# A change to a kernel

A Trainium2 kernel in raw Bass. Each change is traced through the code before it is run; then its result is given, and at the end why.

## The inputs

From the reference program:

~~~python
D_MODEL = 1024
BATCH = 1
SEQ = 2048
DEPTH = 1
CHUNK = 64
GM_BLOCK = 128
GM_HEADS = 4
GM_HEAD_DIM = 128
GM_DIM = GM_HEADS * GM_HEAD_DIM
HG_HEADS = 4
HG_DK = 128
HG_DV = 128
HG_FDIM = HG_HEADS * HG_DK
HG_IDIM = HG_HEADS * HG_DV
N_BRANCH = 2
D_FF = 2816
CONV_W = 3
EPS = 1e-6
TINY = 1e-30
LB_MAX = 0.999
IN_SIZES = (GM_DIM, GM_DIM, HG_FDIM, HG_FDIM, HG_IDIM, HG_IDIM, N_BRANCH * D_MODEL)
IN_COLS = 2 * GM_DIM + 2 * HG_FDIM + 2 * HG_IDIM + N_BRANCH * D_MODEL
kernel_name = "hybrid_gmlp_hgrn2_convffn_trunk"
_drawn_inputs = setup_inputs
def setup_inputs(seed: int = 0) -> dict:
    key = jax.random.key(seed)
    ks = jax.random.split(key, 20)
    f32 = jnp.float32
    def nrm(k, shape, scale):
        return jax.random.normal(k, shape, f32) * scale
    return {
        "x": nrm(ks[0], (BATCH, SEQ, D_MODEL), 1.0),
        "mix_norm": 1.0 + nrm(ks[1], (DEPTH, D_MODEL), 0.05),
        "w_in": nrm(ks[2], (DEPTH, D_MODEL, IN_COLS), D_MODEL ** -0.5),
        "gm_ln_g": 1.0 + nrm(ks[3], (DEPTH, GM_DIM), 0.05),
        "gm_ln_b": nrm(ks[4], (DEPTH, GM_DIM), 0.02),
        "gm_ws": nrm(ks[5], (DEPTH, GM_HEADS, GM_BLOCK, GM_BLOCK), GM_BLOCK ** -0.5),
        "gm_bs": 1.0 + nrm(ks[6], (DEPTH, GM_HEADS, GM_BLOCK), 0.1),
        "hg_lb_logits": nrm(ks[7], (DEPTH, HG_FDIM), 0.5),
        "hg_norm_g": 1.0 + nrm(ks[8], (DEPTH, HG_DV), 0.05),
        "w_br_gm": nrm(ks[9], (DEPTH, GM_DIM, D_MODEL), GM_DIM ** -0.5),
        "w_br_hg": nrm(ks[10], (DEPTH, HG_IDIM, D_MODEL), HG_IDIM ** -0.5),
        "w_out": nrm(ks[11], (DEPTH, D_MODEL, D_MODEL), D_MODEL ** -0.5),
        "ffn_norm": 1.0 + nrm(ks[12], (DEPTH, D_MODEL), 0.05),
        "w_up": nrm(ks[13], (DEPTH, D_MODEL, 2 * D_FF), D_MODEL ** -0.5),
        "conv_w": nrm(ks[14], (DEPTH, CONV_W, 2 * D_FF), CONV_W ** -0.5),
        "conv_b": nrm(ks[15], (DEPTH, 2 * D_FF), 0.02),
        "w_down": nrm(ks[16], (DEPTH, D_FF, D_MODEL), D_FF ** -0.5),
        "final_norm": 1.0 + nrm(ks[17], (D_MODEL,), 0.05),
    }
def setup_inputs(seed=0):
    import zlib
    import numpy as np
    out = dict(_drawn_inputs(seed))
    spreads = {}
    factors = {'gm_ln_g': 4.112,
     'gm_ln_b': 8.0,
     'hg_norm_g': 3.474,
     'conv_b': 4.232,
     'gm_bs': 2.955,
     'ffn_norm': 2.711}
    for name, (base, spread) in spreads.items():
        noise = np.random.default_rng([zlib.crc32(name.encode()), seed]).standard_normal(out[name].shape)
        drawn = base * np.exp(spread * noise) if base else spread * noise
        out[name] = __import__('jax').numpy.asarray(drawn.astype(out[name].dtype))
    for name, factor in factors.items():
        out[name] = (out[name] * factor).astype(out[name].dtype)
    return out
~~~

## The kernel

This version passes the check below. Parts that the changes do not touch are left out, as marked.

~~~python
import concourse.bass as bass
from concourse import mybir
F32 = mybir.dt.float32
F32R = mybir.dt.float32r
U32 = mybir.dt.uint32
ACT = mybir.ActivationFunctionType
ALU = mybir.AluOpType
P = 128
D = 1024
SEQ = 2048
TT = 512
NT = SEQ // TT
NC = TT // P
KD = D // P
NH = 4
FF = 2816
KF = FF // P
EPS = 1e-6
TINY = 1e-30
# ... lines 20 to 26 stand in the diff
U_OUT = U_MIX + 2 * KD
U_UP = U_OUT + KD
U_DOWN = U_UP + 2 * KF
UNITS = U_DOWN + 3 * KD
DOWN_SPLIT = [0, 8, 15, KF]
V_BANKS = (2, 3, 0, 1)
B_TOK = 1
B_HEAD = B_TOK + 1
B_MIX = B_HEAD + 3 * NH
# ... lines 36 to 39 left out
C_MIXN, C_FFNN, C_FINN = 0, KD, 2 * KD
# ... lines 41 to 45 left out
N_PAR = C_CB + 2 * KF
# ... lines 47 to 76 left out
def spread(ap, s):
    return ap.unsqueeze(len(ap.shape)).broadcast_to(list(ap.shape) + [s])
def build(nc, x_t, w_units, par, masks_in, ident_in, gm_wt, ln_b, gm_bs, out):
# ... lines 80 to 90 left out
        at = top[0]
# ... lines 92 to 94 left out
    UNIT = KD * P * 4
    at_ring = room(3 * 2 * UNIT)
    w_both = [place(f"w_both{i}", [P, 2, KD, P], F32R, at_ring + 2 * i * UNIT) for i in range(3)]
    w_hi, w_lo = ([w[:, n, :, :] for w in w_both] for n in range(2))
    raw = [place(f"raw{i}", [P, KD, P], F32, at_ring + (4 + i) * UNIT) for i in range(2)]
# ... lines 100 to 102 left out
    x_in = place("x_in", [P, KD, TT], F32, at_lo)
# ... lines 104 to 111 left out
    params = place("params", [P, N_PAR])
    lower = place("lower", [P, 4, NH])
    masks = place("masks", [P, NC * P + len(LEVELS) * NC * P // 2], U32)
# ... lines 115 to 119 left out
    gm_w = place("gm_w", [P, NH, P])
# ... lines 121 to 140 left out
    k_first = {s: place(f"k_first{s}", [P, TT // 2], F32, y_at + 3 * BLK + n * BLK // 2)
               for n, s in enumerate(LEVELS) if s > 1}
    q_both = place("q_both", [P, NC, P + P // 2], F32, y_at + 9 * BLK)
    q0, q_right1 = q_both[:, :, 0:P], q_both[:, :, P:P + P // 2]
    q_right = {s: place(f"qr{s}", [P, TT // 2], F32, y_at + 10 * BLK + n * BLK // 2)
               for n, s in enumerate(LEVELS) if s > 1}
    t_at = y_at + 14 * BLK
    total = {}
    for s in LEVELS + [P]:
# ... lines 150 to 169 left out
    sig_f, sig_nf, sig_q, sig_og = (temp(n, i) for i, n in enumerate(("sig_f", "sig_nf", "sig_q", "sig_og")))
# ... lines 171 to 188 left out
    lnb_row, bs_row = temp("lnb_row", 0), temp("bs_row", 2)
# ... lines 190 to 197 left out
    par_in, consts_in, masks_here, res_in, out_sent = sem("par_in"), sem("consts_in"), sem("masks_here"), sem("res_in"), sem("out_sent")
# ... lines 199 to 201 left out
    half_unit_in, half_hi_made = sem("half_unit_in"), sem("half_hi_made")
    back_made, sums_back = sem("back_made"), sem("sums_back")
    hx_hi_made, hx_lo_made, rms_spread = sem("hx_hi_made"), sem("hx_lo_made"), sem("rms_spread")
    raw_in = [sem("raw_in0"), sem("raw_in1")]
    hi_out = [sem("hi_out0"), sem("hi_out1")]
    lo_out = [sem("lo_out0"), sem("lo_out1")]
    both_in = [sem("both_in0"), sem("both_in1"), sem("both_in2")]
    hi_made, lo_made, unit_done = sem("hi_made"), sem("lo_made"), sem("unit_done")
    evac = [sem("evac0"), sem("evac1")]
    N_CONST = 16 * 3
# ... lines 212 to 215 left out
    for s in LEVELS:
        names += [f"kc{s}" if s > 1 else "kr2", f"kl{2 * s}", f"t{2 * s}"]
    for s in LEVELS:
# ... lines 219 to 252 left out
    pro_dve, pro_act, pro_pe, pro_pool = sem("pro_dve"), sem("pro_act"), sem("pro_pe"), sem("pro_pool")
    def par_col(c, n=1):
        return params[:, c:c + n]
    def par_dyn(c, i):
        return params[:, bass.ds(c + i, 1)]
    mask_of, at = {0: masks[:, 0:TT]}, TT
    for s in LEVELS:
        mask_of[s] = masks[:, at:at + TT // 2]
        at += TT // 2
    level_masks, level_masks_in = (m.rearrange("p (n a q) -> p n a q", a=2, q=P)
                                   for m in (masks[:, TT:], masks_in[:, TT:]))
    N_MASKS = 16 * (2 + 2 * len(LEVELS))
    level_place = {64: (5, 0), 32: (5, 1), 16: (6, 0), 8: (6, 1), 4: (7, 0), 2: (7, 1)}
    def level_out(s):
        b, half = level_place[s]
        return bank[b][:, half * TT // 2:(half + 1) * TT // 2]
    w_split = nc.dram_tensor("w_split", (UNITS, P, 2, KD, P), F32R, kind="Internal").ap()
    def slot_of(t, u):
        return u % 2 if t == 0 else (t * UNITS + u - UNITS + 2) % 3
    def turn_of(t, u):
# ... lines 273 to 279 stand in the diff
    block.__enter__()
    @block.sync
# ... lines 282 to 287 stand in the diff
            sp.wait_ge(hi_made, u + 1)
            sp.dma_start(w_split[u, :, 0, :, :].bitcast(F32), w_hi[s].bitcast(F32)).then_inc(hi_out[s], 16)
            sp.wait_ge(lo_made, u + 1)
# ... lines 291 to 300 stand in the diff
                for out_of in (hi_out, lo_out):
                    sp.wait_ge(out_of[s], 16 * (UNITS // 2))
            if t == 1:
                for out_of in (hi_out, lo_out):
                    sp.wait_ge(out_of[u % 2], 16 * (u // 2 + 1))
            sp.dma_start(w_both[s][:, :, :, :].bitcast(F32), w_split[u].bitcast(F32)).then_inc(both_in[s], 16)
        def load_x(tile, c):
            here = x_next_in[c // (KD // 2)] if tile else x_first_in[c]
            sp.dma_start(x_in[:, c, :], x_t[tile, :, c, :]).then_inc(here, 16)
        def load_res(t, c):
            if c == 0:
                sp.wait_ge(*mix_dve.at("a1", t * (KD // 2) + 1))
            sp.dma_start(res[:, c, :], x_t[t, :, c, :]).then_inc(res_in, 16)
# ... lines 314 to 321 stand in the diff
        load_raw(1)
# ... lines 323 to 330 stand in the diff
                    for c in range(2 * (u - 7), 2 * (u - 7) + 2):
                        send(t - 1, c)
                if t == 0 and U_MIX + 10 <= u < U_MIX + 10 + KD // 2:
                    for c in range(2 * (u - U_MIX - 10), 2 * (u - U_MIX - 10) + 2):
                        load_res(t, c)
                if t and U_MIX + 12 <= u < U_MIX + 12 + KD:
                    load_res(t, u - U_MIX - 12)
                if t + 1 < NT and U_DOWN + 3 <= u < U_DOWN + 7:
                    if u == U_DOWN + 3:
                        sp.wait_ge(unit_done, t * UNITS + U_DOWN)
                    for c in range(2 * (u - U_DOWN - 3), 2 * (u - U_DOWN - 3) + 2):
# ... lines 342 to 356 stand in the diff
            for c in range(KD):
                sp.wait_ge(last_out, n * KD + c + 1)
                sp.dma_start(out[NT, :, c, tokens_of[n]], res[:, c, tokens_of[n]]).then_inc(out_sent, 16)
        sp.wait_ge(out_sent, 16 * (NT + 1) * KD)
    @block.gpsimd
# ... lines 362 to 383 stand in the diff
        def unit_behind(t, u, i=0):
            u += i
            act.wait_ge(unit_done, t * UNITS + u + 1)
            if t or u + 2 >= UNITS:
                return
            slot = u % 2
            act.wait_ge(raw_in[slot], 16 * (u // 2 + 2))
            act.wait_ge(hi_out[slot], 16 * (u // 2 + 1))
            act.activation(w_hi[slot], raw[slot][:, :, :], ACT.Copy).then_inc(hi_made, 1)
        def pre_square(turn, c):
# ... lines 394 to 397 left out
            act.activation(h_f32[c % 2][:, :], x_in[:, c, :], ACT.Square).then_inc(*pre_act.did("sq"))
        def norm_rms(turn):
            if turn == 0:
                act.wait_ge(first_ssq, 1)
                act.activation(tok_n[:, 0, :], bank[5][:, 0:NC + 2], ACT.Sqrt, bias=eps[:, 0:1],
                               scale=1.0 / D).then_inc(*norm_act.did("rms"))
                return
            act.wait_ge(*norm_pe.at("spread", turn))
            act.activation(rms_next[:, :], bank[7][:, :], ACT.Sqrt, bias=eps[:, 0:1],
                           scale=1.0 / D).then_inc(*norm_act.did("rms"))
        def norm_hi(turn, a, b):
# ... lines 409 to 416 stand in the diff
            act.sem_inc(evac[j], 1)
        def first_hi(c):
            act.wait_ge(x_first_in[c], 16)
            act.activation(hx_hi[:, c, :], x_in[:, c, :], ACT.Copy, scale=par_col(C_MIXN + c)).then_inc(hx_hi_made, 1)
        def first_weights(j):
            act.wait_ge(raw_in[j], 16)
            act.activation(w_hi[j], raw[j][:, :, :], ACT.Copy).then_inc(hi_made, 1)
        first_hi(0)
        act.wait_ge(half_unit_in, 16)
        act.activation(w_hi[0][:, 0:NC, :], raw[0][:, 0:NC, :], ACT.Copy).then_inc(half_hi_made, 1)
        act.wait_ge(raw_in[0], 16)
        act.activation(w_hi[0][:, NC:KD, :], raw[0][:, NC:KD, :], ACT.Copy).then_inc(hi_made, 1)
# ... lines 429 to 442 left out
        for t in range(0, NT):
# ... lines 444 to 480 left out
            for h in range(0, NH):
# ... lines 482 to 486 left out
                unit_behind(t, U_HEAD, u)
                act.activation(sig_f[:, :], bank[0][:, :], ACT.Sigmoid).then_inc(*head_act.did("sig_f"))
                act.activation(sig_nf[:, :], bank[0][:, :], ACT.Sigmoid, scale=-1.0).then_inc(evac[0], 1)
                unit_behind(t, U_HEAD + 1, u)
                act.activation(sig_q[:, :], bank[1][:, :], ACT.Sigmoid).then_inc(*head_act.did("sig_q"))
                unit_behind(t, U_HEAD + 2, u)
# ... lines 493 to 495 left out
                unit_behind(t, U_HEAD + 3, u)
                act.activation(sig_og[:, :], bank[1][:, :], ACT.Sigmoid).then_inc(*head_act.did("sig_og"))
                unit_behind(t, U_HEAD + 4, u)
# ... lines 499 to 502 left out
                unit_behind(t, U_HEAD + 5, u)
# ... lines 504 to 511 left out
            for p in range(KD // 2):
                unit_behind(t, U_MIX + 4 * p)
                act.activation(gate_a[NH + p], bank[0][:, :], ACT.Sigmoid).then_inc(evac[0], 1)
                unit_behind(t, U_MIX + 4 * p + 1)
                act.activation(gate_b[NH + p], bank[1][:, :], ACT.Sigmoid).then_inc(evac[1], 1)
                for j in range(2):
                    unit_behind(t, U_MIX + 4 * p + 2 + j)
# ... lines 519 to 533 left out
            unit_behind(t, U_UP)
# ... lines 535 to 549 left out
            for f in range(KF):
                if f:
                    unit_behind(t, U_UP, f * 2)
# ... lines 553 to 556 left out
                unit_behind(t, U_UP + 1, f * 2)
# ... lines 558 to 560 left out
            for p in range(KD // 2):
                for j in range(2):
                    if (t, p, j) == (NT - 1, KD // 2 - 1, 1):
                        continue
                    for part in range(3):
                        unit_behind(t, U_DOWN + 6 * p + 3 * j + part)
# ... lines 567 to 590 left out
    def _(dve):
        def inverse(tok, diag, steps, turn, made):
            dve.reciprocal(tok[:, 1, :], tok[:, 0, :]).then_inc(*steps.did("inv"))
            dve.wait_ge(*steps.at("inv", turn))
            dve.tensor_tensor(blocks(diag[:, :], P), ident[:, :].unsqueeze(1).broadcast_to([P, NC, P]),
# ... lines 596 to 606 left out
        def norm_parts(turn, src, col, a, b):
            def whole(c):
                if c == 0 and turn == 0:
                    dve.wait_ge(rms_spread, 1)
                else:
                    dve.wait_ge(*norm_dve.at(f"lo{c - 2}" if c > 1 else "inv", turn))
                dve.scalar_tensor_tensor(out=h_f32[c % 2][:, :], in0=src[:, c, :], scalar=par_col(col + c),
                                         in1=rms_next[:, :] if turn else rms_first[:, :], op0=ALU.mult,
                                         op1=ALU.mult).then_inc(*norm_dve.did(f"f{c}"))
            if a == 0:
                whole(0)
            for c in range(a, b):
                if c + 1 < KD:
                    whole(c + 1)
                dve.wait_ge(*norm_act.at(f"hi{c}", turn))
                dve.tensor_tensor(h_lo[:, c, :], h_f32[c % 2][:, :], h_hi[:, c, :].bitcast(F32),
                                  ALU.subtract).then_inc(*norm_dve.did(f"lo{c}"))
# ... lines 624 to 631 left out
        dve.wait_ge(par_in, 16)
        lb = par_col(C_LB, NH)
        dve.tensor_tensor(lower[:, 0, :], lb, lb, ALU.subtract).then_inc(pro_dve, 1)
# ... lines 635 to 639 left out
        dve.tensor_tensor(lower[:, 1, :], lower[:, 3, :], lower[:, 3, :], ALU.subtract).then_inc(pro_dve, 1)
        dve.wait_ge(pro_dve, 5)
        dve.tensor_scalar(lower[:, 2, :], lower[:, 1, :], 0.0, LB_MAX, ALU.max, ALU.min).then_inc(pro_dve, 1)
        dve.wait_ge(pro_dve, 6)
        dve.tensor_scalar(lower[:, 3, :], lower[:, 2, :], -1.0, 1.0, ALU.mult, ALU.add).then_inc(pro_dve, 1)
        def first_lo(c):
            dve.wait_ge(hx_hi_made, c + 1)
            dve.scalar_tensor_tensor(out=hx_lo[:, c, :], in0=x_in[:, c, :], scalar=par_col(C_MIXN + c),
                                     in1=hx_hi[:, c, :].bitcast(F32), op0=ALU.mult,
                                     op1=ALU.subtract).then_inc(hx_lo_made, 1)
        def backwards(hi, lo):
# ... lines 651 to 667 stand in the diff
            dve.wait_ge(*done_act.at("sum_hi", turn))
            dve.tensor_tensor(r_lo[:, :], sum_r[:, :], r_hi[:, :].bitcast(F32), ALU.subtract).then_inc(*done_dve.did("sum_lo"))
            dve.wait_ge(*norm_dve.at(f"lo{KD - 1}", turn + 1))
            backwards(h_hi, h_lo)
            dve.wait_ge(*fin_act.at("rms", turn))
            dve.reciprocal(rms_done[:, :], rms_done[:, :]).then_inc(*fin_dve.did("inv"))
            dve.wait_ge(*fin_dve.at("inv", turn))
            for c in range(KD):
# ... lines 676 to 681 stand in the diff
                final_out(t - 1)
            for c in range(NC):
                if c < 2:
                    dve.wait_ge(*tok_act.at(f"v{c}", t))
                else:
                    dve.wait_ge(evac[V_BANKS[c]], t * B_TILE + B_HEAD)
                dve.bn_stats(out=stats[:, c, :], in_=v_tok[:, c, :]).then_inc(*ln_dve.did(f"bn{c}"))
            if t == 0:
                dve.wait_ge(consts_in, N_CONST)
                dve.wait_ge(pro_pe, 1)
                dve.tensor_tensor(gm_b[:, :, :], blocks(bank[3][:, :], P), blocks(bs_row[:, :], P),
                                  ALU.add).then_inc(pro_dve, 1)
                dve.wait_ge(masks_here, N_MASKS)
                dve.wait_ge(pro_dve, 8)
            dve.wait_ge(*ln_dve.at(f"bn{NC - 1}", t))
            dve.memset(scratch[:, 0:1], 0.0)
            for c in range(NC):
# ... lines 699 to 712 stand in the diff
                next_lo = U_HEAD + 6 * h + 2
                keep = lower[:, 3, bass.ds(h, 1)]
                def then(name):
                    dve.wait_ge(*head_dve.at(name, it))
                dve.wait_ge(evac[0], used + 1)
                for dst, src in zip(parities(kp[:, :]), by_parity(sig_nf[:, :])):
                    op = dve.tensor_scalar(dst, src, keep, None, ALU.mult)
                op.then_inc(*head_dve.did("k"))
                dve.wait_ge(*head_act.at("sig_f", it))
                for dst, src in zip(parities(total[1][:, :]), by_parity(sig_f[:, :])):
                    op = dve.tensor_scalar(dst, src, keep, lower[:, 2, bass.ds(h, 1)], ALU.mult, ALU.add)
# ... lines 724 to 730 stand in the diff
                op.then_inc(evac[1], 1)
                then("floor")
                dve.wait_ge(evac[1], used + 1)
                dve.tensor_tensor(blocks(qp[:, :], P), q0, blocks(total[1][:, :], P),
                                  ALU.mult).then_inc(*head_dve.did("qp1"))
                then("qp1")
                def pairs(ap):
# ... lines 738 to 749 stand in the diff
                                        half_of(kp[:, :], s, True)).then_inc(*head_dve.did("kr2"))
                        k_l = half_of(kp[:, :], s, False)
                    else:
                        k_l = interleaved(k_first[s][:, :], s)
                        dve.tensor_copy(k_l, half_of(k_all[:, :], s, False)).then_inc(*head_dve.did(f"kc{s}"))
                        then(f"kc{s}")
                    dve.tensor_tensor(half_of(k_all[:, :], s, False), k_l, spread(t_r, s),
                                      ALU.mult).then_inc(*head_dve.did(f"kl{2 * s}"))
                    dve.tensor_tensor(total[2 * s][:, :].rearrange("p (a n) -> p a n", a=2), t_l, t_r,
                                      ALU.mult).then_inc(*head_dve.did(f"t{2 * s}"))
                for s in LEVELS:
                    q_r = half_of(qp[:, :], s, True)
                    t_l = half_of(total[s][:, :], 1, False)[:, :, :, 0]
                    if s == 1:
                        then("qr1")
                        dve.tensor_tensor(pairs(q_r), q_first, t_l.rearrange("p a (n q) -> p a n q", n=2),
                                          ALU.mult).then_inc(*head_dve.did("qp2"))
                        continue
                    then(f"qp{s}")
                    q_s = q_right[s][:, :].rearrange("p (a n s) -> p a n s", a=2, s=s)
                    dve.tensor_copy(q_s, q_r).then_inc(*head_dve.did(f"qr{s}"))
# ... lines 771 to 777 stand in the diff
                for c in range(NC):
                    dve.tensor_scalar(v_head[:, c * P:(c + 1) * P], v_tok[:, c, bass.ts(h, P)], moments[:, c, 0:1],
                                      spreads[:, 1, c:c + 1], ALU.subtract, ALU.mult).then_inc(*head_dve.did(f"vh{c}"))
                for n, (s, made, before) in enumerate(((1, "s1", f"vh{NC - 1}"), (0, "s1", "m1"), (2, "s2_4", "m0"),
                                                       (4, "s2_4", "m2"), (8, "s8_16", "m4"), (16, "s8_16", "m8"),
                                                       (32, "s32_64", "m16"), (64, "s32_64", "m32"))):
                    dve.wait_ge(*zero_dve.at("scores", t))
                    dve.wait_ge(*head_pe.at(made, it))
                    then(before)
                    dve.memset(scratch[:, n:n + 1], 0.0)
                    if s == 1:
                        dve.copy_predicated(pairs(half_of(scores[:, :], 1, True)),
                                            mask_of[1].rearrange("p (b n q) -> p b n q", b=2, n=2),
                                            first[:, :, :, P:P + P // 2]).then_inc(*head_dve.did("m1"))
                    elif s:
                        dve.copy_predicated(half_of(scores[:, :], s, True),
                                            mask_of[s].rearrange("p (a n s) -> p a n s", a=2, s=s),
                                            level_out(s).rearrange("p (a n s) -> p a n s", a=2, s=s)).then_inc(*head_dve.did(f"m{s}"))
                    else:
                        dve.copy_predicated(scores[:, :].rearrange("p (b n q) -> p b n q", b=2, n=2),
# ... lines 798 to 804 stand in the diff
                    if (t, c) == (NT - 1, NC - 1):
                        dve.memset(scratch[:, 0:1], 0.0).then_inc(*head_dve.did(f"st{c + 1}"))
                        continue
                    dve.scalar_tensor_tensor(out=state[:, c + 1, :] if c + 1 < NC else carry[:, h, :],
                                             in0=state[:, c, :], scalar=total[P][:, lain(c):lain(c) + 1],
                                             in1=bank[2][:, lain(c) * P:(lain(c) + 1) * P], op0=ALU.mult,
                                             op1=ALU.add).then_inc(*head_dve.did(f"st{c + 1}"))
                dve.wait_ge(*head_pe.at("mix", it))
                dve.scalar_tensor_tensor(out=blocks(gm_mix[:, :], P), in0=blocks(bank[3][:, :], P),
                                         scalar=par_dyn(C_LNG, h),
                                         in1=gm_b[:, bass.ds(h, 1), :].broadcast_to([P, NC, P]),
                                         op0=ALU.mult, op1=ALU.add).then_inc(*head_dve.did("mix"))
                dve.wait_ge(*head_act.at("sq_hi", it))
                dve.tensor_tensor(sq_lo[:, :], head_o[:, :], sq_hi[:, :].bitcast(F32),
                                  ALU.subtract).then_inc(*head_dve.did("sq_lo"))
                then("mix")
                dve.wait_ge(evac[1], used + 3)
                dve.tensor_tensor(gm_mix[:, :], gm_mix[:, :], u_act[:, h, :], ALU.mult).then_inc(*head_dve.did("a"))
                then("a")
                dve.tensor_scalar(a_hi[:, h, :], gm_mix[:, :], 1.0, None, ALU.mult).then_inc(*head_dve.did("a_hi"))
# ... lines 825 to 831 stand in the diff
                dve.tensor_tensor(head_o[:, :], head_o[:, :], bank[4][:, :], ALU.mult).then_inc(*head_dve.did("unit"))
                then("unit")
                for n, o in enumerate(parities(head_o[:, :])):
                    og = og_act[:, :].rearrange("p (n a q) -> p n a q", a=2, q=P)[:, :, n, :]
                    op = dve.scalar_tensor_tensor(out=og, in0=o[:, :, ::-1] if n else o, scalar=par_col(C_HGN), in1=og,
                                                  op0=ALU.mult, op1=ALU.mult)
                op.then_inc(*head_dve.did("b"))
                then("b")
                dve.tensor_scalar(b_hi[:, h, :], og_act[:, :], 1.0, None, ALU.mult).then_inc(*head_dve.did("b_hi"))
                then("b_hi")
                dve.tensor_tensor(b_lo[:, h, :], og_act[:, :], b_hi[:, h, :].bitcast(F32),
                                  ALU.subtract).then_inc(*head_dve.did("b_lo"))
            dve.wait_ge(evac[0], t * B_TILE + B_MIX)
            for c in range(KD):
# ... lines 846 to 850 left out
                dve.wait_ge(unit_done, t * UNITS + (U_MIX + 4 * p + 2 + j + 1))
# ... lines 852 to 860 left out
                dve.tensor_tensor(y_lo[:, c, :], y_f32[:, :], y_hi[:, c, :].bitcast(F32),
                                  ALU.subtract).then_inc(*mix_dve.did(f"y_lo{j}"))
            dve.memset(sum_r[:, :], 0.0).then_inc(*zero_dve.did("sum_out"))
            for p in range(0, KD // 2):
# ... lines 865 to 867 left out
                for j in range(2):
                    c = p * 2 + j
                    dve.wait_ge(unit_done, t * UNITS + p * 2 + (U_OUT + j + 1))
# ... lines 871 to 880 left out
                    dve.tensor_tensor(h_lo[:, c, :], h_f32[j][:, :], h_hi[:, c, :].bitcast(F32),
                                      ALU.subtract).then_inc(*out_dve.did(f"lo{j}"))
            dve.wait_ge(*out_dve.before((t + 1) * (KD // 2)))
            dve.wait_ge(*ffn_act.at("sum_hi", t))
            dve.tensor_tensor(r_lo[:, :], sum_r[:, :], r_hi[:, :].bitcast(F32), ALU.subtract).then_inc(*ffn_dve.did("sum_lo"))
            dve.wait_ge(*ffn_act.at("rms", t))
            dve.reciprocal(rms_inv[:, :], rms_inv[:, :]).then_inc(*ffn_dve.did("inv"))
            def column(f, j):
                it, col = t * KF + f, t * (2 * KF) + f + j * KF
                dve.wait_ge(unit_done, t * UNITS + f * 2 + (U_UP + j + 1))
# ... lines 891 to 910 left out
                dve.wait_ge(*up_act.at("silu", it))
                dve.wait_ge(*up_dve.at("e1", it))
                if it:
                    dve.wait_ge(*up_dve.at("g_lo", it - 1))
                dve.tensor_tensor(g_f32[:, :], silu[:, :], conv[1][:, :], ALU.mult).then_inc(*up_dve.did("g"))
            def g_lower(f):
                dve.wait_ge(*up_act.at("g_hi", t * KF + f))
                dve.tensor_tensor(g_lo[:, f, :], g_f32[:, :], g_hi[:, f, :].bitcast(F32),
# ... lines 919 to 930 stand in the diff
            taps(KF - 1, 1)
            product(KF - 1)
            g_lower(KF - 1)
            dve.memset(sum_r[:, :], 0.0).then_inc(*zero_dve.did("sum_down"))
            dve.memset(sum_n[:, :], 0.0).then_inc(*zero_dve.did("sum_n"))
            dve.wait_ge(*zero_dve.at("sum_n", t))
            for p in range(KD // 2):
                if p == 2 and t + 1 < NT:
                    dve.wait_ge(*next_act.at("sum_hi", t))
                    dve.tensor_tensor(n_lo[:, :], sum_n[:, :], n_hi[:, :].bitcast(F32),
                                      ALU.subtract).then_inc(*next_dve.did("sum_lo"))
                for j in range(2):
                    if t + 1 < NT and (p, j) == (2, 1):
                        norm_inv(t + 1)
                    if t + 1 < NT and (p, j) in ((2, 1), (3, 0)):
                        norm_parts(t + 1, x_in, C_MIXN, 4 * (p - 2), 4 * (p - 1))
# ... lines 947 to 952 left out
                    dve.wait_ge(unit_done, t * UNITS + (U_DOWN + 3 * c + 3))
# ... lines 954 to 962 left out
        def last_inverse(n):
# ... lines 964 to 966 left out
            dve.tensor_tensor(blocks(diag_r[:, tokens_of[n]], P), ident[:, :].unsqueeze(1).broadcast_to([P, 2, P]),
# ... lines 968 to 982 left out
    def _(pe):
        def products(t, u, i, dst, rhs_hi, rhs_lo, n, first=True, last=True, off=0, ready=None, done=True,
                     within=None, of=None):
            u += i
            slot = slot_of(t, u)
            if ready is None:
                weights_here(pe, t, u, False)
                for k in range(n):
                    pe.matmul(dst, w_hi[slot][:, off + k, :], rhs_hi(k), start=first and k == 0, stop=False)
                    pe.matmul(dst, w_hi[slot][:, off + k, :], rhs_lo(k), start=False, stop=False)
# ... lines 993 to 996 left out
                for k in range(n):
                    mm = pe.matmul(dst, w_lo[slot][:, off + k, :], rhs_hi(k), start=False, stop=last and k == n - 1)
            else:
                weights_here(pe, t, u, True)
                for k in range(n):
                    pe.wait_ge(*ready[0](k))
                    pe.matmul(dst, w_hi[slot][:, off + k, :], rhs_hi(k), start=first and k == 0, stop=False)
                    pe.matmul(dst, w_lo[slot][:, off + k, :], rhs_hi(k), start=False, stop=False)
                    pe.wait_ge(*ready[1](k))
                    mm = pe.matmul(dst, w_hi[slot][:, off + k, :], rhs_lo(k), start=False, stop=last and k == n - 1)
# ... lines 1007 to 1012 left out
        def token_sums(dst, sums):
            for c in range(NC):
                mm = pe.matmul(dst[:, c:c + 1], sums[:, c * P:(c + 1) * P], ones[:, 0:1], start=True, stop=True)
            return mm
        def norm_spread(dst, diag, made, pe_steps):
            pe.wait_ge(made, 1)
            pe.matmul(dst[:, :], ones[:, :], diag[:, :], start=True, stop=True).then_inc(*pe_steps.did("spread"))
        def sums_spread(dst, hi, lo, made, pe_steps):
            pe.wait_ge(*made)
            pe.matmul(dst[:, :], ones_r[:, :], hi[:, :], start=True, stop=False)
            pe.matmul(dst[:, :], ones_r[:, :], lo[:, :], start=False, stop=True).then_inc(*pe_steps.did("spread"))
        def columns(whole, back, k, c, is_v):
            if is_v:
                return whole[:, k, c * P:(c + 1) * P]
            return back[:, k, c - NC // 2, :] if c >= NC // 2 else whole[:, k, 2 * c * P:(2 * c + 1) * P]
        def for_tokens(t, n, dst, is_v):
            u, slot = U_TOK + n, slot_of(t, U_TOK + n)
            n %= 4
            weights_here(pe, t, u, True)
            if not is_v:
                pe.wait_ge(back_made, 2 * t + 2)
            for k in range(2 * n, 2 * n + 2):
                cols = slice((k % 2) * NC, (k % 2 + 1) * NC)
                w = [w_hi[slot][:, cols, :], w_lo[slot][:, cols, :]]
                if is_v:
                    pe.wait_ge(*norm_act.at(f"hi{k}", t))
                    pe.wait_ge(*norm_dve.at(f"lo{k}", t))
                for c in range(NC):
                    hi, lo = (columns(*of, k, c, is_v) for of in ((h_hi, back_hi), (h_lo, back_lo)))
                    if is_v and k == 0 and c >= 2:
                        pe.wait_ge(evac[V_BANKS[c]], t * B_TILE + B_TOK)
                    pe.matmul(dst[c][:, :], hi, w[0], start=k == 0, stop=False)
                    pe.matmul(dst[c][:, :], hi, w[1], start=False, stop=False)
                    mm = pe.matmul(dst[c][:, :], lo, w[0], start=False, stop=k == KD - 1)
            mm.then_inc(unit_done, 1)
        def flip(dst, src, chunks):
            for c in range(chunks):
                mm = pe.transpose(dst[:, c * P:(c + 1) * P], src[:, c * P:(c + 1) * P], ident[:, :])
            return mm
        def level(s):
            for pair in range(NC // 2):
                dst, q_r = (ap.rearrange("p (a n) -> p a n", a=2)[:, :, pair * P // 2:(pair + 1) * P // 2]
                            for ap in (level_out(s), q_right[s][:, :]))
                mm = pe.matmul(dst, k_first[s][:, pair * P:(pair + 1) * P], q_r, start=True, stop=True)
            return mm
        def for_first_tokens(n, dst, is_v):
            slot, n4 = slot_of(0, U_TOK + n), n % 4
# ... lines 1060 to 1062 left out
                pe.wait_ge(half_hi_made, 1)
            if not is_v:
                pe.wait_ge(back_made, 2)
            for lower in range(2):
                if lower:
                    weights_here(pe, 0, U_TOK + n, True)
                for k in range(2 * n4, 2 * n4 + 2):
                    cols = slice((k % 2) * NC, (k % 2 + 1) * NC)
                    if n == 0 and k == 1:
# ... lines 1072 to 1078 stand in the diff
                            mm = pe.matmul(dst[c][:, :], hi, w_lo[slot][:, cols, :], start=False, stop=k == KD - 1)
                            continue
                        if is_v and k == 0 and c >= 2:
                            pe.wait_ge(evac[V_BANKS[c]], B_TOK)
# ... lines 1083 to 1088 stand in the diff
        for n in range(WARM_UP):
            pe.matmul(bank[7][:, 0:P], ones[:, :], ones[:, :], start=True, stop=True)
        for t in range(0, NT):
            for n in range(4):
                if t == 0:
                    for_first_tokens(n, [bank[b] for b in V_BANKS], True)
                    if n == 2:
                        pe.wait_ge(*pre_dve.at("sum", KD - 1))
                        token_sums(bank[5], sum_n)
# ... lines 1098 to 1115 left out
            if t == 0:
                pe.wait_ge(pro_pool, 3)
                for h in range(NH):
                    mm = pe.matmul(bank[3][:, h * P:(h + 1) * P], lnb_row[:, h * P:(h + 1) * P], gm_w[:, h, :],
# ... lines 1120 to 1128 left out
            for h in range(0, NH):
# ... lines 1130 to 1132 left out
                from_h(t, U_HEAD, u, 0, used, within=o_sum if h else None, of=h - 1)
                from_h(t, U_HEAD + 1, u, 1, used)
                from_h(t, U_HEAD + 2, u, 0, used + 1)
                from_h(t, U_HEAD + 3, u, 1, used + 1)
# ... lines 1137 to 1142 left out
                from_h(t, U_HEAD + 4, u, 0, used + 2)
# ... lines 1144 to 1150 left out
                from_h(t, U_HEAD + 5, u, 1, used + 2)
# ... lines 1152 to 1167 left out
                for c in range(NC):
                    cols = slice(c * P, (c + 1) * P)
                    mm = pe.matmul(bank[3][:, cols], v_head[:, cols], gm_w[:, h, :], start=True, stop=True)
                mm.then_inc(*head_pe.did("mix"))
            def gates(u, uses):
                for j in range(2):
                    from_h(t, U_MIX + j, u, j, uses, within=o_sum if u == 0 and j == 0 else None, of=NH - 1)
            def branches(j, u):
                products(t, U_MIX + 2 + j, u, bank[4 + j][:, :], lambda k: b_hi[:, k, :],
                         lambda k: b_lo[:, k, :], NH, done=False)
                products(t, U_MIX + 2 + j, u, bank[6 + j][:, :], lambda k: a_hi[:, k, :],
# ... lines 1179 to 1199 left out
            from_h(t, U_UP, 0, 0, t * B_TILE + B_UP, (lambda k: out_act.at(f"hi{k % 2}", pair(k)),
# ... lines 1201 to 1203 left out
            for n in range(2):
                at = n * KD // 2
                products(t, U_UP + 1, 0, bank[1][:, :], lambda k: h_hi[:, at + k, :], lambda k: h_lo[:, at + k, :],
                         KD // 2, first=n == 0, last=n == 1, off=at, done=n == 1)
            for f in range(1, KF):
                for j in range(2):
                    from_h(t, U_UP + j, f * 2, j, t * B_TILE + (f - 1) + B_UP, to=2 * (f % 2) + j)
            def down(c, i, ready=None):
                j = c % 2
                for part in range(3):
# ... lines 1214 to 1216 left out
                    products(t, U_DOWN + 3 * c + part, i, bank[j][:, :], lambda k: g_hi[:, a + k, :],
# ... lines 1218 to 1236 left out
        for n in range(2):
            for part in range(3):
                u, a, b = U_DOWN + 3 * (KD - 1) + part, DOWN_SPLIT[part], DOWN_SPLIT[part + 1]
                slot = slot_of(NT - 1, u)
                weights_here(pe, NT - 1, u, True)
                for k in range(b - a):
                    pe.matmul(bank[1 + n][:, 0:HT], w_hi[slot][:, k, :], g_hi[:, a + k, tokens_of[n]], start=a + k == 0, stop=False)
                    pe.matmul(bank[1 + n][:, 0:HT], w_hi[slot][:, k, :], g_lo[:, a + k, tokens_of[n]], start=False, stop=False)
                for k in range(b - a):
                    mm = pe.matmul(bank[1 + n][:, 0:HT], w_lo[slot][:, k, :], g_hi[:, a + k, tokens_of[n]], start=False,
# ... lines 1247 to 1256 left out
_ORDER = ("x_t", "w_units", "par", "masks_in", "ident_in", "gm_wt", "ln_b", "gm_bs")
# ... lines 1258 to 1260 left out
def _units(inputs):
# ... lines 1262 to 1268 left out
    out = np.zeros((UNITS + 2, P, KD, P), np.float32)
    n = 0
    for at in (i_at, v_at):
# ... lines 1272 to 1298 left out
def _masks():
# ... lines 1300 to 1302 left out
    for s in LEVELS:
# ... lines 1304 to 1306 left out
def kernel(**inputs):
# ... lines 1308 to 1313 left out
    par = np.zeros((P, N_PAR), np.float32)
    for at, a in ((C_MIXN, inputs["mix_norm"][0]), (C_FFNN, inputs["ffn_norm"][0]), (C_FINN, inputs["final_norm"]),
# ... lines 1316 to 1318 left out
        par[:, at:at + cols.shape[1]] = cols
    arrays = {
        "x_t": x_t,
        "w_units": _units(inputs),
        "par": par,
        "masks_in": _masks(),
        "ident_in": np.eye(P, dtype=np.float32),
        "gm_wt": np.ascontiguousarray(inputs["gm_ws"][0].transpose(2, 0, 1)),
        "ln_b": np.ascontiguousarray(inputs["gm_ln_b"][0:1]),
        "gm_bs": np.ascontiguousarray(inputs["gm_bs"][0].reshape(1, NH * P)),
# ... lines 1329 to 1337 left out
~~~

## The check

Each version is built for the chip and then run in the instruction-level simulator with its race detector on. The run must end, and the outputs must be finite and agree with the reference within bounds. A version can fail by a data race, a semaphore race, a deadlock, NaN or inf, wrong values, a read of memory that it has not written, or a refusal by the build. The simulator fills memory that was never written with NaN and refuses most reads of bytes that still belong to an earlier tile.

## Change 1, to the kernel above

~~~diff
--- before.py
+++ after.py
@@ -20,7 +20,7 @@
 LB_MAX = 0.999
 LEVELS = [1, 2, 4, 8, 16, 32, 64]
 GM_CHUNK = 64
-WARM_UP = 14
+WARM_UP = 13
 U_TOK = 0
 U_HEAD = U_TOK + KD
 U_MIX = U_HEAD + 6 * NH
@@ -273,7 +273,7 @@
         return (t * UNITS + u - UNITS) // 3 + 1
     def weights_here(pe, t, u, lo):
         if t:
-            pe.wait_ge(both_in[slot_of(t, u)], 16 * turn_of(t, u))
+            pe.wait_ge(both_in[slot_of(t, u)], 16 * (turn_of(t, u) + (slot_of(t, u) == slot_of(1, 0))))
         else:
             pe.wait_ge(lo_made if lo else hi_made, u + 1)
     block = nc.Block()
@@ -282,6 +282,10 @@
     def _(sp):
         def load_raw(u):
             src = w_units[(u + KD // 2) % KD if u < U_HEAD else u]
+            if u == 0:
+                sp.dma_start(raw[0][:, 0:NC, :], src[:, 0:NC, :]).then_inc(half_unit_in, 16)
+                sp.dma_start(raw[0][:, NC:KD, :], src[:, NC:KD, :]).then_inc(raw_in[0], 16)
+                return
             sp.dma_start(raw[u % 2][:, :, :], src).then_inc(raw_in[u % 2], 16)
         def first_tile(u):
             s = u % 2
@@ -291,10 +295,17 @@
             if u + 2 < UNITS:
                 load_raw(u + 2)
             sp.dma_start(w_split[u, :, 1, :, :].bitcast(F32), w_lo[s].bitcast(F32)).then_inc(lo_out[s], 16)
+            if u == UNITS - 2:
+                s = slot_of(1, 0)
+                sp.wait_ge(hi_out[0], 16)
+                sp.dma_start(w_hi[s].bitcast(F32), w_split[0, :, 0, :, :].bitcast(F32)).then_inc(both_in[s], 16)
         def later_tile(t, u):
             g, s = t * UNITS + u - UNITS, slot_of(t, u)
             if g == 0:
                 sp.wait_ge(lo_made, UNITS)
+                sp.wait_ge(lo_out[0], 16)
+                sp.dma_start(w_lo[s].bitcast(F32), w_split[u, :, 1, :, :].bitcast(F32)).then_inc(both_in[s], 16)
+                return
             else:
                 sp.wait_ge(unit_done, UNITS + g - 2)
             if 0 < g < 3:
@@ -314,8 +325,8 @@
         def send(turn, c):
             sp.wait_ge(*fin_dve.at(f"o{c}", turn))
             sp.dma_start(out[turn + 1, :, c, :], res[:, c, :]).then_inc(out_sent, 16)
-        sp.dma_start(params[:, :], par).then_inc(par_in, 16)
         load_x(0, 0)
+        load_raw(0)
         load_x(0, 1)
         load_x(0, 2)
         load_x(0, 3)
@@ -323,8 +334,6 @@
         for c in range(4, KD):
             load_x(0, c)
         sp.dma_start(ident[:, :], ident_in).then_inc(ident_here, 16)
-        consts = ((gm_w[:, :, :], gm_wt), (lnb_row[:, :], ln_b.broadcast_to([P, NH * P])),
-                  (bs_row[:, :], gm_bs.broadcast_to([P, NH * P])))
         for t in range(NT):
             for u in range(UNITS):
                 if t and 7 <= u < 11:
@@ -342,15 +351,6 @@
                         load_x(t + 1, c)
                 if t == 0:
                     first_tile(u)
-                    if 2 <= u < 5:
-                        sp.dma_start(consts[u - 2][0], consts[u - 2][1]).then_inc(consts_in, 16)
-                    if u == 5:
-                        sp.dma_start(masks[:, 0:TT], masks_in[:, 0:TT]).then_inc(masks_here, 16)
-                        sp.dma_start(level_masks[:, :, 0, :], level_masks_in[:, :, 0, :]).then_inc(masks_here, 16)
-                    if u == 6:
-                        for n, s in enumerate(LEVELS):
-                            sp.dma_start(level_masks[s:P, n, 1, :], level_masks_in[0:P - s, n, 1, :]).then_inc(masks_here, 16)
-                            sp.dma_start(level_masks[0:s, n, 1, :], level_masks_in[s:2 * s, n, 1, :]).then_inc(masks_here, 16)
                 else:
                     later_tile(t, u)
         for n in range(2):
@@ -362,22 +362,29 @@
     def _(po):
         po.memset(carry[:, :, :], 0.0).then_inc(pro_pool, 1)
         po.memset(halo[:, 0:2 * KF, :], 0.0).then_inc(pro_pool, 1)
-        for u in range(UNITS):
+        consts = ((gm_w[:, :, :], gm_wt), (lnb_row[:, :], ln_b.broadcast_to([P, NH * P])),
+                  (bs_row[:, :], gm_bs.broadcast_to([P, NH * P])))
+        for n, (dst, src) in enumerate(consts):
+            po.wait_ge(lo_made, 3 + n)
+            po.dma_start(dst, src).then_inc(consts_in, 16)
+        po.wait_ge(lo_made, 6)
+        po.dma_start(masks[:, 0:TT], masks_in[:, 0:TT]).then_inc(masks_here, 16)
+        po.dma_start(level_masks[:, :, 0, :], level_masks_in[:, :, 0, :]).then_inc(masks_here, 16)
+        for n, s in enumerate(LEVELS):
+            po.dma_start(level_masks[s:P, n, 1, :], level_masks_in[0:P - s, n, 1, :]).then_inc(masks_here, 16)
+            po.dma_start(level_masks[0:s, n, 1, :], level_masks_in[s:2 * s, n, 1, :]).then_inc(masks_here, 16)
+        po.wait_ge(consts_in, N_CONST)
+        po.wait_ge(pro_pool, 2)
+        po.memset(gm_w[GM_CHUNK:P, :, 0:GM_CHUNK], 0.0).then_inc(pro_pool, 1)
+        po.wait_ge(pro_pool, 3)
+        for u in range(U_MIX + 2, UNITS):
             j = u % 2
-            if u == 8:
-                po.wait_ge(consts_in, N_CONST)
-                po.wait_ge(lo_made, 8)
-                po.memset(gm_w[GM_CHUNK:P, :, 0:GM_CHUNK], 0.0).then_inc(pro_pool, 1)
-                po.wait_ge(pro_pool, 3)
-            if U_HEAD + 2 <= u < U_MIX + 2 or U_UP + 2 <= u < U_DOWN + 2:
+            if U_UP + 2 <= u < U_DOWN + 2:
                 continue
             if u in (U_MIX + 2, U_DOWN + 2):
                 po.wait_ge(lo_made, u)
-            if u == 0:
-                po.wait_ge(hx_lo_made, 2)
             po.wait_ge(hi_made, u + 1)
-            if u >= 2:
-                po.wait_ge(lo_out[j], 16 * (u // 2))
+            po.wait_ge(lo_out[j], 16 * (u // 2))
             po.tensor_tensor(w_lo[j], raw[j][:, :, :], w_hi[j].bitcast(F32), ALU.subtract).then_inc(lo_made, 1)
     @block.scalar
     def _(act):
@@ -409,8 +416,7 @@
             for c in range(a, b):
                 act.wait_ge(*norm_dve.at(f"f{c}", turn))
                 act.activation(h_hi[:, c, :], h_f32[c % 2][:, :], ACT.Copy).then_inc(*norm_act.did(f"hi{c}"))
-        act.dma_start(raw[0][:, 0:NC, :], w_units[KD // 2, :, 0:NC, :]).then_inc(half_unit_in, 16)
-        act.dma_start(raw[0][:, NC:KD, :], w_units[KD // 2, :, NC:KD, :]).then_inc(raw_in[0], 16)
+        act.dma_start(params[:, :], par).then_inc(par_in, 16)
         act.wait_ge(pro_dve, 2)
         act.activation(lower[:, 1, :], lower[:, 0, :], ACT.Exp).then_inc(pro_act, 1)
         for j in range(2):
@@ -651,17 +657,30 @@
             for dst, src in ((back_hi, hi), (back_lo, lo)):
                 v = src[:, :, :].bitcast(F32).rearrange("p k (n a q) -> p k n a q", a=2, q=P)
                 dve.tensor_copy(dst[:, :, :, :], v[:, :, :, 1, ::-1]).then_inc(back_made, 1)
+        def weights_lower(u):
+            dve.wait_ge(hi_made, u + 1)
+            if u:
+                dve.wait_ge(lo_made, u)
+            if u >= 2:
+                dve.wait_ge(lo_out[u % 2], 16 * (u // 2))
+            dve.tensor_tensor(w_lo[u % 2], raw[u % 2][:, :, :], w_hi[u % 2].bitcast(F32),
+                              ALU.subtract).then_inc(lo_made, 1)
         for c in range(0, KD, 2):
             first_lo(c)
             first_lo(c + 1)
+            weights_lower(c // 2)
             pre_sum(0, c)
             pre_sum(0, c + 1)
         dve.wait_ge(*pre_dve.before(KD))
         dve.tensor_copy(blocks(sum_r[:, 0:TT // 2], P), by_parity(sum_n[:, :])[1]).then_inc(sums_back, 1)
         backwards(hx_hi, hx_lo)
+        weights_lower(4)
         dve.wait_ge(ident_here, 16)
         norm_inv(0)
-        norm_parts(0, x_in, C_MIXN, 0, KD)
+        weights_lower(5)
+        for c in range(0, KD, 2):
+            norm_parts(0, x_in, C_MIXN, c, c + 2)
+            weights_lower(6 + c // 2)
         dve.wait_ge(pro_pool, 2)
         dve.wait_ge(pro_dve, 7)
         def final_out(turn):
@@ -676,6 +695,9 @@
                 dve.scalar_tensor_tensor(out=res[:, c, :], in0=res[:, c, :], scalar=par_col(C_FINN + c),
                                          in1=rms_done[:, :], op0=ALU.mult,
                                          op1=ALU.mult).then_inc(*fin_dve.did(f"o{c}"))
+        def weights_lo(t, u):
+            if t == 0:
+                weights_lower(u)
         for t in range(0, NT):
             dve.memset(scores[:, :], 0.0).then_inc(*zero_dve.did("scores"))
             if t:
@@ -699,14 +721,6 @@
                 dve.bn_aggr(out=moments[:, c, :], in_=stats[:, c, :]).then_inc(*ln_dve.did(f"ag{c}"))
             dve.wait_ge(*ln_act.at("std", t))
             dve.reciprocal(spreads[:, 1, :], spreads[:, 0, :]).then_inc(*ln_dve.did("inv"))
-            def weights_lo(u):
-                if t:
-                    return
-                dve.wait_ge(lo_made, u)
-                dve.wait_ge(hi_made, u + 1)
-                dve.wait_ge(lo_out[u % 2], 16 * (u // 2))
-                dve.tensor_tensor(w_lo[u % 2], raw[u % 2][:, :, :], w_hi[u % 2].bitcast(F32),
-                                  ALU.subtract).then_inc(lo_made, 1)
             for h in range(0, NH):
                 it = t * NH + h
                 used = t * B_TILE + h * 3 + B_HEAD
@@ -724,7 +738,7 @@
                 op.then_inc(*head_dve.did("forget"))
                 then("forget")
                 dve.tensor_scalar(total[1][:, :], total[1][:, :], TINY, None, ALU.max).then_inc(*head_dve.did("floor"))
-                weights_lo(next_lo)
+                weights_lo(t, next_lo)
                 dve.wait_ge(*head_act.at("sig_q", it))
                 for n, (sig, q) in enumerate(zip(by_parity(sig_q[:, :]), by_parity(bank[1][:, :]))):
                     op = dve.tensor_tensor(q0[:, n * (NC // 2):(n + 1) * (NC // 2), :], sig, q, ALU.mult)
@@ -738,12 +752,12 @@
                     return ap.rearrange("p a (n q) s -> p a n (q s)", n=2)
                 q_first = q_right1.rearrange("p (a n) q -> p a n q", a=2)
                 dve.tensor_copy(q_first, pairs(half_of(qp[:, :], 1, True))).then_inc(*head_dve.did("qr1"))
-                weights_lo(next_lo + 1)
+                weights_lo(t, next_lo + 1)
                 for s in LEVELS:
                     if s > 1:
                         then(f"t{s}")
                     if s == 16:
-                        weights_lo(next_lo + 2)
+                        weights_lo(t, next_lo + 2)
                     t_l, t_r = (half_of(total[s][:, :], 1, n)[:, :, :, 0] for n in (False, True))
                     if s == 1:
                         dve.tensor_copy(half_of(k_all[:, :], s, True),
@@ -771,7 +785,7 @@
                     if s == 16:
                         dve.wait_ge(*head_act.at("sig_og", it))
                         dve.tensor_tensor(og_act[:, :], sig_og[:, :], bank[1][:, :], ALU.mult).then_inc(evac[1], 1)
-                        weights_lo(next_lo + 3)
+                        weights_lo(t, next_lo + 3)
                     then(f"qr{s}")
                     dve.tensor_tensor(q_r, q_s, spread(t_l, s), ALU.mult).then_inc(*head_dve.did(f"qp{2 * s}"))
                 dve.wait_ge(*ln_dve.at("inv", t))
@@ -798,7 +812,7 @@
                                             mask_of[0].rearrange("p (b n q) -> p b n q", b=2, n=2),
                                             first[:, :, :, 0:P]).then_inc(*head_dve.did("m0"))
                 dve.tensor_copy(state[:, 0, :], carry[:, h, :]).then_inc(*head_dve.did("st0"))
-                weights_lo(next_lo + 4)
+                weights_lo(t, next_lo + 4)
                 dve.wait_ge(*head_pe.at("update", it))
                 for c in range(NC):
                     then(f"st{c}")
@@ -825,7 +839,7 @@
                 then("a_hi")
                 dve.tensor_tensor(a_lo[:, h, :], gm_mix[:, :], a_hi[:, h, :].bitcast(F32),
                                   ALU.subtract).then_inc(*head_dve.did("a_lo"))
-                weights_lo(next_lo + 5)
+                weights_lo(t, next_lo + 5)
                 dve.wait_ge(*head_act.at("o_rms", it))
                 dve.reciprocal(head_o[:, :], head_o[:, :]).then_inc(*head_dve.did("inv"))
                 then("inv")
@@ -919,12 +933,12 @@
                                   ALU.subtract).then_inc(*up_dve.did("g_lo"))
             for f in range(KF):
                 column(f, 0)
-                weights_lo(U_UP + 2 * f + 2)
+                weights_lo(t, U_UP + 2 * f + 2)
                 if f:
                     taps(f - 1, 1)
                     product(f - 1)
                 column(f, 1)
-                weights_lo(U_UP + 2 * f + 3)
+                weights_lo(t, U_UP + 2 * f + 3)
                 if f:
                     g_lower(f - 1)
                 taps(f, 0)
@@ -1072,7 +1086,6 @@
                         weights_here(pe, 0, U_TOK, False)
                     if is_v and not lower:
                         pe.wait_ge(hx_hi_made, k + 1)
-                        pe.wait_ge(hx_lo_made, k + 1)
                     for c in range(NC):
                         hi, lo = (columns(*of, k, c, is_v) for of in ((hx_hi, back_hi), (hx_lo, back_lo)))
                         if lower:
@@ -1083,6 +1096,8 @@
                         if n == 4 and k == 0 and c == NC - 1:
                             pe.wait_ge(rms_spread, 1)
                         pe.matmul(dst[c][:, :], hi, w_hi[slot][:, cols, :], start=k == 0, stop=False)
+                        if is_v and c == 0:
+                            pe.wait_ge(hx_lo_made, k + 1)
                         pe.matmul(dst[c][:, :], lo, w_hi[slot][:, cols, :], start=False, stop=False)
             mm.then_inc(unit_done, 1)
         pe.wait_ge(ones_made, 1)
~~~

### Trace

1. Hunks in diff order.
 - `WARM_UP` 14 to 13: warm-up matmuls into bank 7.
 - `weights_here`: one extra 16 on `both_in[slot_of(1, 0)]`.
 - `load_raw(0)`: now split on SP into `half_unit_in` and `raw_in[0]`.
 - `first_tile(UNITS-2)`: new DMA `w_split[0]` high half to `w_hi[2]`. `later_tile` at g = 0: only the low half, then return.
 - SP start: `params` DMA removed, `load_raw(0)` inserted, `consts` and mask DMAs removed.
 - Pool: issues those const and mask DMAs, zeroes part of `gm_w`, and makes low weights only from unit 34.
 - ACT: issues the `params` DMA, no longer raw unit 0.
 - DVE: new `weights_lower`, in the prologue and through `weights_lo(t, u)`.
 - PE: `hx_lo_made` wait moved behind the first high matmul of chunk 0.

2. Constants: U_HEAD = 8, U_MIX = 32, U_OUT = 48, U_UP = 56, U_DOWN = 100, UNITS = 124. `slot_of(1, 0)` = (0+2) % 3 = 2. Slot 2 lies at `at_ring + 4 * UNIT`, so `w_hi[2]` is `raw[0]` and `w_lo[2]` is `raw[1]`.

3. Does the early high load overwrite live `raw[0]`? It is issued at u = 122, behind `sp.wait_ge(hi_made, u + 1)` and `sp.wait_ge(lo_made, u + 1)`, i.e. 123 each. The readers of `raw[0]` for unit 122 are ACT's copy and Pool's subtract, both counted. `if u + 2 < UNITS` is false at 122, so no later load hits it. Unit 123 uses `raw[1]`. The bytes are free.

4. Is `w_split[0, :, 0]` in DRAM by then? `sp.wait_ge(hi_out[0], 16)`: could another DMA's partial counts meet 16? Unit 2's store follows hi_made 3, and ACT made that only after `act.wait_ge(hi_out[slot], 16 * (u // 2 + 1))` = 16 at u = 0. Only unit 0's DMA can supply the first 16. The Trainium skill's DMA page warns about two in-flight DMAs sharing a semaphore; this chain prevents it here.

5. Low half at g = 0: `sp.wait_ge(lo_made, UNITS)` covers unit 123's subtract from `raw[1]`, and `first_tile(123)` waited for hi_made 124. `lo_out[0]` at 16 likewise belongs to unit 0 alone, since unit 2's subtract waits `lo_out[0]` at 16. The early `return` skips the `0 < g < 3` waits, which did not apply at g = 0, and the t = 1 waits, whose needed parts are restated. Shapes are [P, KD, P] on both sides.

6. Counts on `both_in[2]`: two DMAs give 32 for unit (1,0); `weights_here` asks 16*(1+1) = 32. Next slot-2 unit is g = 3, turn 2: 48 delivered, 48 asked. Its DMA waits `unit_done` at 124+3-2 = 125, so unit (1,0) was consumed first. A middle case, g = 60: turn 21, 22*16 delivered and asked. Slots 0 and 1 add nothing: g = 1 is slot 0, asks 16. The equality holds for later tiles too.

7. Raw unit 0: `src` = `w_units[4]`, what ACT loaded before (`KD // 2`). The first half raises `half_unit_in` to 16, the rest `raw_in[0]` to 16; unit 2's load brings 32, asked by `16 * (u // 2 + 2)` at u = 0. No double load: `first_tile` starts at u+2 = 2.

8. `params` on the ACT queue: DVE waits `par_in` before `pro_dve`, and ACT waits `pro_dve` 2 before `first_hi(0)` reads `par_col`. The read is ordered through DVE. A DMA from ACT is legal.

9. Who makes each low unit? DVE prologue: 0 to 3 in the first loop, then 4, 5, then 6 to 9. Heads: `next_lo` = 10+6h up to 33. Pool: 34 to 57. DVE: 58 to 101. Pool: 102 to 123. Every unit is made once. Handoffs: Pool waits lo_made 34 and 102; DVE waits lo_made 58 through `if u:`. No competing increments of `lo_made`.

10. Reuse of `w_lo`: `weights_lower(2)` waits hi_made 3, which ACT raises behind unit_done 1, plus `lo_out[0]` 16. PE and the store are both finished with unit 0. Formula at u = 9: `lo_out[1]` 64, four stores. `weights_lo` formerly carried the same three waits.

11. Can DVE's new waits close a cycle? At c = 0: `hx_lo` 0 and 1, then unit 0 low (needs hi_made 1). PE unit 0 needs only `hx` 0, 1 and lo_made 1, so unit_done 1 follows. At c = 4, unit 2 low needs hi_made 3, behind unit_done 1; PE has what it needs. At c = 6, unit 3 low needs unit_done 2, fed by `hx_lo` 2, 3 and lo_made 2. Unit 4 low needs unit_done 3, whose inputs are `hx` 4, 5 and lo_made 3.

12. The remaining danger is ACT's own order. If all squares preceded unit 2's high copy, DVE would stall before `pre_sum(0, 4)`. Lines 429 to 442 and 444 to 480, which hold that order, are left out, as are 394 to 397. Likewise units 6 to 9 require ACT to interleave `norm_hi` with `unit_behind(0, 4)` to `(0, 7)`; after `norm_parts(0, .., 0, 2)` DVE has produced f0 to f2 only. The printed lines show no cycle, and splitting by two columns matches an ACT sequence that alternates. This stays open, without a printed line for a fault.

13. Pool DMAs: three consts at lo_made 3, 4, 5, as SP did after units 2, 3, 4. Those low units still imply the same hi_made counts, so the temp bytes of `lnb_row` and `bs_row` are entered no earlier in the order than before. Masks: 2 + 14 DMAs = 16, and `N_MASKS` = 16*16. The second mask group moves from lo_made 7 to 6; `masks` is placed without an explicit address.

14. `gm_w` memset: behind `consts_in` 48 and `pro_pool` 2; PE waits `pro_pool` 3 before reading. The dropped lo_made 8 protected Pool's own order, not `gm_w`. SBUF only, legal on Pool. Pool cannot block the prologue, since units 0 to 33 are DVE's.

15. PE: the high matmul reads `hx_hi` (waited), and `pe.wait_ge(hx_lo_made, k + 1)` precedes the first low matmul at c = 0, so c = 1 to 3 follow it. For the non-v units `back_made` 2 covers both copies. The removed Pool wait on `hx_lo_made` 2 has no operand in `w_lo` unit 0; DVE issues it after `first_lo(1)` anyway.

16. Forecast: memory and counts close. The riskiest new access is the DMA into `w_hi[2]` over `raw[0]`, closed by `sp.wait_ge(lo_made, u + 1)` at u = 122. The residual risk is a deadlock in the prologue through ACT's unseen order. A pass is the likelier result.

Verdict before the run: it passes the check (chance of passing: 72 in 100).

### Result

The version passed the check. It also gave the right result on a Trainium2 chip.

## Why change 1 passed

A near version failed with a data race:

~~~text
RaceCondition: Serialization hazard (Pool instruction with Q7 core 4 writing SBUF partitions 64-79 then Pool instruction with Q7 core 0 writing SBUF partitions 64-79): the earlier instruction is Pool instruction #6 and engine Pool is only synchronized with Pool instructions through #4 when the current instruction issues; two Q7 cores both reading, or both writing, the same 16 SBUF partitions at the same time can corrupt data and hang the Pool engine (seen on trn2 hardware). Make the Pool engine wait for the earlier instruction's completion before it issues the current one.
Earlier instruction:
[cut]
~~~

From that version to this one:

~~~diff
--- before.py
+++ after.py
@@ -375,5 +375,7 @@
             po.dma_start(level_masks[0:s, n, 1, :], level_masks_in[s:2 * s, n, 1, :]).then_inc(masks_here, 16)
         po.wait_ge(consts_in, N_CONST)
+        po.wait_ge(pro_pool, 2)
         po.memset(gm_w[GM_CHUNK:P, :, 0:GM_CHUNK], 0.0).then_inc(pro_pool, 1)
+        po.wait_ge(pro_pool, 3)
         for u in range(U_MIX + 2, UNITS):
             j = u % 2
~~~

The place that could most easily have broken is Pool's order with itself. `po.memset(gm_w[GM_CHUNK:P, :, 0:GM_CHUNK], 0.0)` starts at partition 64. Cores are counted from the operand's start, so core 0 writes partitions 64-79. The memsets of `carry` and `halo` start at 0, so there core 4 writes 64-79. Different buffers do not help: the message's rule bars two cores from both reading, or both writing, the same 16 partitions at once.

Before the change, `po.wait_ge(lo_made, 8)` protected that memset, because Pool itself made those eight low units after both memsets. Change 1 moves units 0 to 9 from Pool to DVE, which already made 10 to 33, so up to 10 `lo_made` says nothing about Pool any more. `po.wait_ge(pro_pool, 2)` replaces it.

The near version lacks that wait. Its message, core 4 first and then core 0, fits a start-0 memset followed by the `gm_w` memset. The earlier one, Pool instruction #6, is likely `halo`. `consts_in` counts only DMAs.

`po.wait_ge(pro_pool, 3)` also covers the reverse order, core 0 of the `gm_w` memset against core 4 of the subtract for unit 34, but Pool's wait for `lo_made` 34 orders that pair already, since DVE raised it behind `pro_pe` 1 and PE raised that behind `pro_pool` 3; no run shows its lack alone (not run). The Trainium skill's GPSIMD page supports ordering such pairs: consecutive Pool instructions are not a barrier between cores.

The trace in hindsight. The forecast was right, but the near version's hazard was not examined. Step 14 cites `pro_pool` 2 and says the dropped wait "protected Pool's own order", yet never maps cores to partitions and omits Pool's own wait for 3. Its words "Pool cannot block the prologue" hold, but the reason given is incomplete: DVE there also waits `pro_pool` 2, which Pool's first two memsets supply without any wait. Step 16 names "the DMA into `w_hi[2]` over `raw[0]`" as riskiest; it is well guarded, while the shown failure lay in the `gm_w` memset.

The recounted numbers hold: 32 and 48 on `both_in[2]`, 22*16 at g = 60, 64 at u = 9, units 34 to 57 and 102 to 123 on Pool. Steps 11 and 12 rested partly on left-out ACT lines; the pass settles their doubt about deadlock.

To carry over. When work moves off Pool, list which of its semaphore waits also ordered Pool with itself. For neighbouring Pool instructions with different start partitions, count the cores from each start and look for a completion wait between them.
